# A change to a kernel

A Trainium2 kernel in raw Bass. Each change is traced through the code before it is run; then its result is given, and at the end why.

## The inputs

From the reference program:

~~~python
D_MODEL = 1024
BATCH = 1
SEQ = 256
DEPTH = 1
HEAD_DIM = 64
QBLOCK = 128
EPS = 1e-5
SWA_HEADS = 8
SWA_KV_HEADS = 2
SWA_WINDOW = 128
DIFF_HEADS = 4
NSA_HEADS = 8
NSA_KV_HEADS = 2
CMP_BLOCK = 32
CMP_STRIDE = 16
CMP_HIDDEN = 256
SEL_BLOCK = 64
SEL_TOPN = 16
SEL_QCHUNK = 32
NSA_WINDOW = 512
BRANCH_WIDTH = 512
N_BRANCHES = 3
N_EXPERTS = 32
TOP_K = 4
D_EXPERT = D_MODEL
SWIGLU_LIMIT = 7.0
SWIGLU_ALPHA = 1.702
MOE_BLOCK = 128
A_Q = SWA_HEADS * HEAD_DIM
A_KV = SWA_KV_HEADS * HEAD_DIM
B_QK = DIFF_HEADS * 2 * HEAD_DIM
B_V = DIFF_HEADS * 2 * HEAD_DIM
C_Q = NSA_HEADS * HEAD_DIM
C_KV = NSA_KV_HEADS * HEAD_DIM
NSA_GATES = NSA_HEADS * 3
MERGE_GATES = N_BRANCHES * D_MODEL
IN_SPLITS = (A_Q, A_KV, A_KV, B_QK, B_QK, B_V, C_Q, C_KV, C_KV, C_KV, C_KV, C_KV, C_KV, NSA_GATES, MERGE_GATES)
IN_WIDTH = sum(IN_SPLITS)
DEPTH_2 = 2
GRID_W = 64
CTX_LEN = 256
N_MOD = 9
D_FF = 2816
NA_HEADS = 8
NA_HEAD_DIM = 64
NA_WIDTH = NA_HEADS * NA_HEAD_DIM
NA_KH = 8
NA_KW = 16
def setup_inputs(seed=0):
    out = dict(first_inputs(seed))
    for name, value in second_inputs(seed + 1).items():
        if name != "x":
            out[name + "_2"] = value
    return out
def setup_inputs(seed=0):
    import zlib
    import numpy as np
    out = dict(_drawn_inputs(seed))
    spreads = {}
    factors = {'b_in': 3.574,
     'sinks': 7.095,
     'diff_lambda': 5.343,
     'cmp_pos': 5.94,
     'cmp_b1': 8.0,
     'cmp_b2': 8.0,
     'router_b': 3.652,
     'exp_b1': 8.0,
     'exp_b2': 8.0,
     'mod_b_2': 3.183,
     'norm_g_2': 3.962,
     'na_rpb_2': 8.0,
     'final_g_2': 2.865}
    for name, (base, spread) in spreads.items():
        noise = np.random.default_rng([zlib.crc32(name.encode()), seed]).standard_normal(out[name].shape)
        drawn = base * np.exp(spread * noise) if base else spread * noise
        out[name] = jnp.asarray(drawn.astype(out[name].dtype))
    for name, factor in factors.items():
        out[name] = (out[name] * factor).astype(out[name].dtype)
    return out
~~~

## The kernel

This version passes the check below. Parts that the changes do not touch are left out, as marked.

~~~python
from contextlib import ExitStack
import numpy as np
import concourse.bass as bass
from concourse import mybir
ALU = mybir.AluOpType
ACT = mybir.ActivationFunctionType
F32 = mybir.dt.float32
F32R = mybir.dt.float32r
BF16 = mybir.dt.bfloat16
I32 = mybir.dt.int32
AX_X = mybir.AxisListType.X
P = 128
D = 1024
T = 256
DC = D // P
TB = T // P
EPS1, EPS2 = 1e-5, 1e-6
# ... lines 18 to 39 left out
CONV_ORDER = (1, 2, 0)
# ... lines 41 to 44 left out
VECS = [
    ("c", DC), ("mod_b", 6 * DC), ("norm1", DC), ("norm2", DC), ("b_in", Z_ALL), ("final1", DC),
    ("exp_b1", N_EXPERTS * 2 * DC), ("cmp_pos", 2 * 16), ("cmp_b1", 4),
    ("cmp_b2k", 1), ("cmp_b2v", HD), ("cmp_w2", 4 * P), ("sinks", 8), ("lambda", 4 * HD), ("subln", P),
# ... lines 49 to 57 left out
CONSTS = [("ident", P), ("ones", P), ("before", P), ("iota", P), ("col_mask", GRID_W),
          ("cmp_bias", 2 * 16), ("cmp_valid", 2 * 16), ("fold", CAP)]
CONST_AT = {}
_at = 0
for _name, _width in CONSTS:
# ... lines 63 to 75 stand in the diff
MOE_UNITS = ("gate0", "up0", "gate0_turn", "gate1", "up0_turn", "up1", "gate1_turn", "up1_turn", "down0",
             "gather0", "down1", "gather1", "result", "resultb")
MOE_PLACES = (0, 1, 2, 3, 2, 1, 0, 2, 3, 1, 1, 0, 3, 2)
MU = {name: n for n, name in enumerate(MOE_UNITS)}
TURN_UNITS, TURN_SLOTS, TURN_SIGNALS = len(MOE_UNITS), len(MOE_SLOTS), 18
# ... lines 81 to 87 left out
MOE_RELEASE = [("units", MU[("gate0", "up0", "gate1", "up1", "down0", "down1")[j // 4]] + 1) if j % 4 == 3
               else ("slots", j // 4 * 3 + j % 4 + 1) for j in range(TURN_SLOTS)]
OVER_RELEASE = [("units", (0, 1, 4)[j // 4] + 1) if j % 4 == 3 else ("slots", j // 4 * 3 + j % 4 + 1)
# ... lines 91 to 93 left out
def mods_ending(lo, hi):
    return [6 + s // 4 for s in range(lo, hi) if s % 4 == 3]
class Plan:
    def __init__(self):
        self.units, self.n_units = {}, 0
# ... lines 99 to 102 left out
        self.place, self.landing, self.before = [], [], []
# ... lines 104 to 106 left out
        self.mods_after = {}
# ... lines 108 to 116 left out
    def unit(self, name, n=1):
        self.units[name] = self.n_units
        self.n_units += n
# ... lines 120 to 122 left out
    def gemm(self, name, tensor, index, k_chunks, col0, cols, n_units, mods_every=0, mods_end=0, split=False):
        self.unit(name, n_units)
        self.slots[name] = []
        before = self.n_mod_slots
        for k in range(0, k_chunks, 2):
            self.slots[name].append(len(self.stream))
            if k + 2 < k_chunks:
                self.n_slot_signals += 1
                self.released[len(self.stream)] = ("slots", self.n_slot_signals)
            else:
                self.released[len(self.stream)] = ("units", self.n_units)
            if split:
                self.split_no[len(self.stream)] = len(self.split_at)
                self.split_at.append(len(self.stream))
            self.stream.append((tensor, index, k, 2, col0, cols))
            self.since_mods += 1
            if self.n_mod_slots < 4 * mods_end and self.since_mods >= mods_every:
                self.mod_slots(1)
                self.since_mods = 0
        self.mods_after[name] = [n for n in range(len(MODS)) if before < 4 * n + 4 <= self.n_mod_slots]
        for n in self.mods_after[name]:
            self.unit(mod_unit(n))
    def piece(self, name, z):
        self.unit(name)
        self.slots[name] = len(self.stream)
        self.released[len(self.stream)] = ("units", self.n_units)
        self.stream.append(("w_in", 0, 0, DC, z * P, 2 * P))
    def mod_slots(self, n):
        for _ in range(n):
            block_, layer, g, _ = MODS[self.n_mod_slots // 4]
# ... lines 153 to 157 left out
def make_plan():
# ... lines 159 to 163 left out
    for n, (c0, nc_) in enumerate(Z_PASSES):
        p.gemm(f"z{n}", "w_in", 0, DC, c0 * P, nc_ * P, 2, mods_every=1, mods_end=5)
# ... lines 166 to 169 left out
    for s in range(4):
        p.released[p.slots["cmp_w1"] + s] = ("units", p.n_units)
# ... lines 172 to 181 left out
    for s in range(len(ATT)):
        p.unit(f"turn{s}")
        if s + 1 < len(ATT):
            p.unit(f"scores{s + 1}")
        p.mod_slots(ATT_MOD_SLOTS[s + 1] - ATT_MOD_SLOTS[s])
        p.unit(f"out{s}")
        if s in PIECE_STEPS:
# ... lines 189 to 196 stand in the diff
    p.unit("norm1")
    p.unit("h_turn", 2)
    p.unit("logits")
    p.unit("positions")
    p.unit("gate_turn")
    p.unit("bias_sum", 2)
    p.pads = []
    while p.n_units % 4 != 2:
# ... lines 205 to 210 left out
    p.moe_unit, p.moe_slot, p.moe_signals = p.n_units, len(p.stream), p.n_slot_signals
    assert p.moe_unit % 4 == 0
    p.n_units += TURN_UNITS * PAIRS + len(OVER_UNITS)
    p.stream += [None] * (TURN_SLOTS * PAIRS + OVER_SLOTS)
    p.n_slot_signals += TURN_SIGNALS * PAIRS + OVER_SIGNALS
    for j in range(OVER_SLOTS):
        kind, n = OVER_RELEASE[j]
        base = p.moe_unit + TURN_UNITS * PAIRS if kind == "units" else p.moe_signals + TURN_SIGNALS * PAIRS
        p.released[len(p.stream) - OVER_SLOTS + j] = (kind, base + n)
    p.placed()
    p.after_moe = p.n_units
    p.n_units = p.moe_unit + 4 * max(MOE_USES)
    p.unit("norm2")
    for e, (f, _) in enumerate(FFNS):
# ... lines 225 to 227 left out
        for ab in range(2):
            for n, (c0, nc_) in enumerate(FFN_PASSES):
                p.gemm(f"ffn{e}_{'ab'[ab]}{n}", "ffn_w13", f, DC, ab * FF + c0 * P, nc_ * P, 2,
# ... lines 231 to 233 left out
        p.gemm(f"ffn{e}_out", "ffn_w2", f, FC, 0, D, 2, mods_every=2, mods_end=len(MODS), split=True)
        assert e < 3 or p.n_mod_slots == 4 * len(MODS)
        if e == 1:
            p.gemm("even_qk", "even_w_in", 0, DC, 0, D, 2, split=True)
            p.unit("norm6")
            p.gemm("even_vu", "even_w_in", 0, DC, D, D, 2, split=True)
            p.gemm("even_ctx", "even_w_in", 0, DC, 512, D, 2, split=True)
# ... lines 241 to 250 left out
            p.gemm("even_out", "even_w_out", 0, DC, 0, D, 2)
        if e == 3:
            p.unit("norm9")
            for n in CONV_ORDER:
                p.gemm(f"conv{n}", "conv_w_in", 0, DC, n * D, D, 2, split=True)
            p.gemm("conv_out", "conv_w_out", 0, DC, 0, D, 2)
# ... lines 257 to 259 left out
def mod_buffers():
    at, holder, buffers, earlier = 0, [None] * MOD_SUMS, [], []
    for n, (_, _, _, conds) in enumerate(MODS):
# ... lines 263 to 271 left out
PLAN = make_plan()
U = PLAN.units
# ... lines 274 to 293 left out
    return sum(len(square_parts(m)) for m in range(n))
class Steps:
    def __init__(self, eng, sem):
        self.eng, self.sem, self.n, self.per_turn, self.turn, self.first = eng, sem, 0, 0, None, 0
# ... lines 298 to 302 left out
    def link(self, ins):
        self.done(ins)
        self.settle()
# ... lines 306 to 310 left out
def build(nc, ins, out):
    with ExitStack() as ctx:
# ... lines 313 to 315 left out
        def sem(name):
            if name not in sems:
                sems[name] = ctx.enter_context(nc.semaphore(name))
            return sems[name]
# ... lines 320 to 334 left out
        stats = sb("stats", [P, 4, len(ATT), 4])
        small = sb("small", [P, 704])
# ... lines 337 to 339 left out
        arena = sb("arena", [P, ARENA])
        psum = ctx.enter_context(nc.psum_tensor("psum", [P, 4, 1024], F32))
        def vec(name, *dims):
            at, width = VEC_AT[name]
            v = vecs[:, at:at + width]
            return v
# ... lines 346 to 348 left out
        ident, ones, before = const("ident"), const("ones"), const("before")
        def area(at, *dims):
            n = int(np.prod(dims))
            assert at + n <= ARENA, (at, n)
            v = arena[:, at:at + n]
            if len(dims) == 2:
                v = v.rearrange("p (a b) -> p a b", a=dims[0])
            if len(dims) == 3:
                v = v.rearrange("p (a b c) -> p a b c", a=dims[0], b=dims[1])
            return v
        zT = area(0, 29, T)
        vnat = area(7424, TB, 7 * P)
        alibi_full = area(9216, 1024).bitcast(BF16).rearrange("p (h k) -> p h k", h=8)
        alibi_near = area(10240, 1024).bitcast(BF16).rearrange("p (h k) -> p h k", h=8)
        o_nat = area(13312, TB, 3, 512)
        probs = area(16384, 2, 1024)
        probsT = area(18432, 1024)
        blocks = area(13312, 2, 16 * 32)
        cmpP = area(14336, TB * 8, 16)
# ... lines 368 to 375 stand in the diff
        at = 4096
        for name, n in (("h_nat_high", TB * D), ("h_nat_low", TB * D), ("xg", 2 * DC * 2 * CAP),
                        ("hid0", DC * 2 * CAP), ("hid1", DC * 2 * CAP), ("gate", DC * CAP), ("up", DC * CAP),
                        ("glu", DC * CAP), ("gate_rows", D), ("up_rows", D), ("y_rows0", D), ("y_rows1", D),
# ... lines 380 to 383 left out
        def moe_buf(key, a=None):
            at_, n = moe[key]
            return area(at_, n) if a is None else area(at_, a, n // a)
        gateT, b2_rows = moe_buf("selT0"), moe_buf("y_rows0")
        hm = area(4096, FC, T)
        rpb = area(15360, TB * 8, T)
        z2q, z2k, z2v, z2u = area(4096, 4, T), area(5120, 4, 2 * T), area(7168, 4, 2 * T), area(9216, 4, T)
        vnat2 = area(10240, 4, 512)
        pool_band = area(12288, TB, 4, T)
        cat = area(7168, DC, T)
        na_probs = area(0, 2, 512)
        na_probsT = area(1024, 1024)
        pool_mapped = area(2048, TB, 512)
        na_o = area(3072, TB, 512)
        ctx_scaled = area(10240, DC, T)
        conv_c, conv_y = area(6144, DC, T), area(8192, DC, T)
        conv_z = area(10240, DC, T + 2)
# ... lines 401 to 418 left out
        psum_full = sem("psum_full")
        psum_free = [sem(f"psum_free{i}") for i in range(4)]
        dve_steps = sem("dve_steps")
        def unit(u):
            return psum[:, u % 4, :]
        def open_unit(pe, u, turn=None, per_turn=0, free=None):
            n = u // 4
            if turn is not None:
                pe.wait_ge((free or psum_free)[u % 4], turn * (per_turn // 4) + n)
            elif n:
                pe.wait_ge((free or psum_free)[u % 4], n)
        def await_unit(eng, u, turn=None, per_turn=0, full=None):
            eng.wait_ge(full or psum_full, u + 1 if turn is None else turn * per_turn + (u + 1))
        def await_freed(eng, u, turn=None, per_turn=0, free=None):
            n = u // 4 + 1
            eng.wait_ge((free or psum_free)[u % 4], n if turn is None else turn * (per_turn // 4) + n)
        def await_slot(pe, s):
            pe.wait_ge(landed[PLAN.place[s]], 16 * PLAN.landing[s])
        def await_release(eng, s):
            kind, n = PLAN.released[s]
            eng.wait_ge({"slots": slots_used, "units": psum_full, "mods": sem("mod_slots_used")}[kind], n)
# ... lines 440 to 460 left out
        class Turn:
# ... lines 462 to 474 left out
            def unit(self, name):
                return psum[:, self.place(name), :]
            def await_unit(self, eng, name):
                eng.wait_ge(self.full, self.full_base + (self.number(name) + 1))
            def await_freed(self, eng, name):
                eng.wait_ge(self.free[self.place(name)], self.free_base[self.place(name)] + (self.use(name) + 1))
            def open_unit(self, eng, name):
                eng.wait_ge(self.free[self.place(name)], self.free_base[self.place(name)] + self.use(name))
            def free_unit(self, ins_, name):
                ins_.then_inc(self.free[self.place(name)], 1)
            def await_used(self, eng, j):
                kind, n = MOE_RELEASE[j % TURN_SLOTS]
# ... lines 487 to 535 left out
        def _(sp):
# ... lines 537 to 563 left out
        def _(pool):
# ... lines 565 to 572 left out
        def _(act):
# ... lines 574 to 576 left out
            act.activation(cs[:, :], vec("c"), ACT.Silu).then_inc(sem("cond_ready"), 1)
            act.activation(cs2[:, :, :], vec("cond2").rearrange("p (k s) -> p k s", s=2), ACT.Silu).then_inc(
                sem("cond_ready"), 1)
            def norm(n, src, squares):
                if n in NORM_AFTER:
                    name = NORM_AFTER[n]
                    for part in SINGLES_LAST:
                        some = slice(part[0], part[-1] + 1)
# ... lines 585 to 589 left out
                        act.activation(squares[:, some, :], src[:, some, :], ACT.Square).then_inc(
# ... lines 591 to 594 left out
                act.activation(rstd[:, 1, :], rstd[:, 0, :], ACT.Sqrt).then_inc(sem("root_ready"), 1)
# ... lines 596 to 602 left out
            for b in range(TB):
# ... lines 604 to 606 left out
                act.activation(small[:, 24 * b:24 * b + 24], unit(u)[:, 7 * P:7 * P + 24],
                               ACT.Sigmoid).then_inc(psum_free[u % 4], 1)
            def piece(name, z, dst):
                u = U[name]
                await_unit(act, u)
                for j in range(2):
                    last = act.activation(dst[:, j, :], unit(u)[:, j * T:(j + 1) * T], ACT.Identity,
                                          bias=vec("b_in")[:, z + j:z + j + 1])
# ... lines 615 to 638 left out
            def exps(s):
                kind, blk, g = ATT[s]
                kw = P * (blk + 1)
# ... lines 642 to 648 left out
                if kind == "swa":
                    act.activation(stats[:, 3, s, :], stats[:, 3, s, :], ACT.Exp).then_inc(sem("sink_exp"), 1)
            def turned(s):
                kind, blk, g = ATT[s]
                u = U[f"turn{s}"]
                n = 4 * (blk + 1) * P
                await_unit(act, u)
                act.activation(probsT[:, 0:n], unit(u)[:, 0:n], ACT.Copy).then_inc(psum_free[u % 4], 1)
            exps(0)
            for s in range(len(ATT)):
# ... lines 659 to 678 stand in the diff
            act.dma_start(b2_rows[0:N_EXPERTS, :], ins["exp_b2"]).then_inc(sem("b2_landed"), 16)
            for k in range(DC):
                if k % 2 == 0:
                    act.wait_ge(sem("h1_whole"), k // 2 + 1)
                last = act.activation(hT[:, k, :], hT[:, k, :], ACT.Identity, bias=mod1[:, 3, k:k + 1])
# ... lines 684 to 795 left out
            act.activation(rstd[:, 1, :], rstd[:, 0, :], ACT.Sqrt).then_inc(sem("root_ready"), 1)
            act.activation(small[:, T:2 * T], small[:, 0:T], ACT.Sqrt).then_inc(sem("root_ready"), 1)
# ... lines 798 to 831 left out
            for r in range(ROWS):
                half, blk = r % 2, r // 2
# ... lines 834 to 904 left out
            split_h(10)
            ffn(4)
            norm(11, xT[:, :, :], hT[:, :, :])
        @block.tensor
# ... lines 909 to 917 stand in the diff
                    for j in js:
                        mm = pe.matmul(unit(u0 + j // 4)[:, (j % 4) * T:(j % 4 + 1) * T],
                                       w[:, k % 2, (c0 + j) * P:(c0 + j + 1) * P], rhs(k),
                                       start=(k == 0 and j % 2 == 0), stop=(k == k_chunks - 1),
                                       skip_group_check=True)
                        if k == k_chunks - 1 and (j % 4 == 3 or j == n - 1):
                            mm.then_inc(psum_full, 1)
                    if k % 2 == 1 and k != k_chunks - 1 and js[-1] == n - 1:
                        mm.then_inc(slots_used, 1)
                    return mm
                def await_parts(k):
                    if k % 2 == 0:
# ... lines 930 to 937 stand in the diff
                    await_parts(k)
                    products(k, range(4))
                if halves_last:
                    for j in range(4, n):
                        for k in range(together, k_chunks):
                            mm = products(k, (j,))
                        if j == 5:
                            mm.then_inc(sem("columns_done"), 1)
            def split_gemm(name, k_chunks, n_chunks, high, low, parts_ready=None, halves_last=False, between=None,
                           high_ready=None):
                slots, u0 = PLAN.slots[name], U[name]
                def products(k, js, high_first=None):
                    s = slots[k // 2]
                    wh, wl = high_ap(PLAN.split_no[s], n_chunks * P), low_ap(s, n_chunks * P)
                    def product(j, w, h, first=False, stop=False):
                        return pe.matmul(unit(u0 + j // 4)[:, (j % 4) * T:(j % 4 + 1) * T],
                                         w[:, k % 2, j * P:(j + 1) * P], h[:, k, :], start=first, stop=stop,
                                         skip_group_check=True)
                    last = k == k_chunks - 1
                    if high_first:
                        for j in js:
                            product(j, wh, high, first=k == 0 and j % 2 == 0)
                            product(j, wl, high)
                        high_first()
                        for j in js:
                            mm = product(j, wh, low)
                    else:
                        for j in js:
                            product(j, wh, high, first=k == 0 and j % 2 == 0)
                            product(j, wh, low)
                            mm = product(j, wl, high, stop=last)
                    if last and js[-1] in (3, n_chunks - 1):
                        mm.then_inc(psum_full, 1)
                    elif js[-1] == n_chunks - 1 and k % 2 == 1:
                        mm.then_inc(slots_used, 1)
                    return mm
                def await_parts(k):
                    if k % 2 == 0:
                        pe.wait_ge(sem("w_split"), PLAN.split_no[slots[k // 2]] + 1)
                    if parts_ready:
                        parts_ready(k)
                halves = range(4), range(4, n_chunks)
                for half in range(2):
                    open_unit(pe, u0 + half)
                    for k in range(2):
                        if half == 0 and k == 0 and high_ready:
                            pe.wait_ge(sem("w_split"), PLAN.split_no[slots[0]] + 1)
                            high_ready()
                            products(0, halves[0], lambda: parts_ready(0))
                            continue
                        if half == 0:
                            await_parts(k)
                        products(k, halves[half])
                if between:
                    between()
                together = k_chunks - 4 if halves_last else k_chunks
                for k in range(2, together):
                    await_parts(k)
                    for half in range(2):
                        products(k, halves[half])
                for k in range(together, k_chunks):
                    await_parts(k)
                    products(k, halves[0])
                if halves_last:
                    for j in halves[1]:
                        for k in range(together, k_chunks):
# ... lines 1004 to 1117 left out
            for b in range(TB):
                u = U["cmp_turn"] + b
                open_unit(pe, u)
# ... lines 1121 to 1123 left out
            def scores(s):
                kind, blk, g = ATT[s]
                u = U[f"scores{s}"]
                rows = slice(64 * g, 64 * g + 64)
                open_unit(pe, u)
                for j in range(4):
                    qz, kz = {"swa": (Z_QA + j, Z_KA), "slc": (Z_QC + j, Z_KSL), "win": (Z_QC + j, Z_KWN),
                              "diff": (Z_QB + j, Z_KB + j)}[kind]
                    mm = pe.matmul(unit(u)[:, j * T:j * T + P * (blk + 1)], zT[rows, qz, blk * P:(blk + 1) * P],
                                   zT[rows, kz, 0:P * (blk + 1)], start=True, stop=True)
                mm.then_inc(psum_full, 1)
            def turn(s):
                kind, blk, g = ATT[s]
                nb = blk + 1
                u = U[f"turn{s}"]
                await_freed(pe, U[f"scores{s}"])
                open_unit(pe, u)
# ... lines 1141 to 1145 left out
            def apply(s):
                kind, blk, g = ATT[s]
                nb = blk + 1
                await_freed(pe, U[f"turn{s}"])
                u = U[f"out{s}"]
                open_unit(pe, u)
                dv = P if kind == "diff" else HD
                for j in range(4):
                    col = {"swa": HD * g, "slc": 5 * P + HD * g, "win": 6 * P + HD * g, "diff": P * (1 + j)}[kind]
# ... lines 1155 to 1160 left out
            open_unit(pe, u)
# ... lines 1162 to 1172 left out
            for s in range(len(ATT)):
                turn(s)
                if s + 1 < len(ATT):
                    scores(s + 1)
                apply(s)
                if s in PIECE_STEPS:
# ... lines 1179 to 1199 stand in the diff
            for b in range(TB):
                open_unit(pe, U["h_turn"] + b)
            for k in range(DC):
                if k % 2 == 0:
                    pe.wait_ge(sem("h1_parts"), k // 2 + 1)
# ... lines 1205 to 1209 left out
            open_unit(pe, u)
# ... lines 1211 to 1218 left out
            open_unit(pe, u)
# ... lines 1220 to 1227 left out
            open_unit(pe, u)
# ... lines 1229 to 1233 left out
            for k in range(DC):
                u = U["bias_sum"] + k // 4
                if k % 4 == 0:
                    open_unit(pe, u)
# ... lines 1238 to 1241 left out
            for name in PLAN.pads:
                open_unit(pe, U[name])
# ... lines 1244 to 1256 left out
            for half in range(2):
                open_unit(pe, U["gather"] + half)
                gather(unit(U["gather"] + half), half).then_inc(psum_full, 1)
            pe.wait_ge(sem("xg_ready"), 2)
            for half in range(2):
                pe.sem_inc(psum_free[2 + half], 1)
            def experts(c, last=False, over=False):
# ... lines 1264 to 1313 left out
                def gather_taken(half):
                    pe.wait_ge(sem("xg_ready" + c.x), c.gathers * 2 + (half + 3))
                    pe.sem_inc(c.free[MOE_PLACES[MU[f"gather{half}"]]], 1)
# ... lines 1317 to 1343 left out
            with pe.If(most > CAP):
                for q in range(4):
                    pe.wait_ge(psum_free[q], PLAN.moe_unit // 4 + MOE_USES[q])
                pe.sem_inc(full_x, TURN_UNITS)
                pe.sem_inc(used_x, TURN_SIGNALS)
                def before_pairs(r):
# ... lines 1350 to 1354 left out
                    for half in range(2):
                        pe.sem_inc(free_x[2 + half], 1)
# ... lines 1357 to 1359 left out
            for q in range(4):
                if MOE_USES[q] < max(MOE_USES):
                    pe.sem_inc(psum_free[q], max(MOE_USES) - MOE_USES[q])
            def results_added():
                pe.wait_ge(sem("x_ready"), 2)
                pe.sem_inc(psum_full, U["norm2"] - PLAN.after_moe)
            norm(2, hT, results_added)
            def ffn(e, normed, norm_between=None):
# ... lines 1368 to 1374 left out
                split_gemm(f"ffn{e}_out", FC, DC, m_high, m_low,
                           lambda k: k % 4 or pe.wait_ge(sem("ffn_hidden"), 6 * e + k // 4 + 1), halves_last=True,
# ... lines 1377 to 1383 left out
            def na_scores(s):
                blk, pair = NA_STEPS[s]
# ... lines 1386 to 1425 left out
            for s in range(len(NA_STEPS)):
                if s + 1 < len(NA_STEPS):
                    na_scores(s + 1)
                blk, pair = NA_STEPS[s]
# ... lines 1430 to 1461 left out
            for n in CONV_ORDER:
                first = n == CONV_ORDER[0]
                split_gemm(f"conv{n}", DC, DC, h_high, h_low, after_norm(9) if first else None,
                           halves_last=n == CONV_ORDER[-1], high_ready=first_high(9) if first else None)
            gemm("conv_out", DC, DC, [(lambda k: conv_y[:, k, :], 0, DC)],
                 lambda k: pe.wait_ge(sem("conv_ready"), k // 2 + 1), halves_last=True)
# ... lines 1468 to 1471 left out
        def _(dve):
            steps = Steps(dve, dve_steps)
            link = steps.link
            def wide(v, n):
                return v[:, :, None].broadcast_to([v.shape[0], v.shape[1], n])
# ... lines 1477 to 1480 left out
            def finish(ins_, u, done):
                free(ins_, u)
                await_freed(dve, u)
                dve.sem_inc(sem(done), 1)
            dve.wait_ge(sem("vecs_landed"), 16)
            dve.wait_ge(sem("cond_ready"), 2)
            def mod_slot(i):
# ... lines 1488 to 1510 left out
                if pair == 3:
                    dve.sem_inc(sem("mod_partials"), 1)
            def modulation(n):
                block_, layer, g, conds = MODS[n]
                u = U[mod_unit(n)]
                await_unit(dve, u)
                if block_ == 1:
                    free(dve.tensor_tensor(mod1[:, g, :], unit(u)[:, 0:DC], vec("mod_b")[:, g * DC:(g + 1) * DC],
                                           ALU.add), u)
                    if g in (1, 4):
                        await_freed(dve, u)
                        link(dve.scalar_tensor_tensor(mod1[:, g, :], mod1[:, g, :], 1.0,
                                                      vec("norm1" if g == 1 else "norm2"), ALU.add, ALU.mult))
                    return
                m = mod2[:, layer, g, :, 0:conds]
                at = (layer * N_MOD + g) * DC
                free(dve.tensor_tensor(m, unit(u)[:, 0:conds * DC].rearrange("p (k s) -> p k s", s=conds),
                                       wide(vec("mod_b2")[:, at:at + DC], conds), ALU.add), u)
                if g % 3 == 1:
                    await_freed(dve, u)
                    at = (layer * 3 + g // 3) * DC
                    link(dve.scalar_tensor_tensor(m, m, 1.0, wide(vec("norm_g2")[:, at:at + DC], conds), ALU.add,
                                                  ALU.mult))
                if g in (2, 8):
                    await_freed(dve, u)
                    link(dve.tensor_scalar(m, m, 0.5, None, ALU.mult))
# ... lines 1537 to 1551 left out
            def parts(n, src, dst, scale, shift):
# ... lines 1553 to 1557 left out
                if n in (1, N_NORMS - 1):
                    for some in PAIRS_OF:
                        scaled(some).then_inc(sem("h1_whole" if n == 1 else "y_parts"), 1)
                    return
                for part, some in enumerate(SINGLES_FIRST):
                    scaled(some).then_inc(sem("h_whole"), 1)
# ... lines 1564 to 1573 left out
            dve.tensor_reduce(small[:, 410:412], lp[:, 0::2, :], AX_X, ALU.add).then_inc(sem("lambda_dots"), 1)
# ... lines 1575 to 1586 left out
            link(dve.tensor_scalar(vec("subln"), vec("subln"), 1.0 - LAM_INIT, None, ALU.mult))
# ... lines 1588 to 1612 left out
            dve.tensor_tensor(small[:, 192:196], unit(u)[:, 30:128:32], vec("cmp_b1"), ALU.add).then_inc(
# ... lines 1614 to 1632 left out
            link(dve.tensor_reduce(small[:, 360:376], cp, AX_X, ALU.max))
            dve.tensor_tensor(cp, cp, wide(small[:, 360:376], NCMP), ALU.subtract).then_inc(sem("cmp_shifted"), 1)
            dve.wait_ge(sem("cmp_exp"), 1)
            link(dve.tensor_reduce(small[:, 376:392], cp, AX_X, ALU.add))
            link(dve.reciprocal(small[:, 376:392], small[:, 376:392]))
            link(dve.tensor_tensor(cp, cp, wide(small[:, 376:392], NCMP), ALU.mult))
            for b in range(TB):
                cv = const("cmp_valid")[:, None, 16 * b:16 * b + NCMP].broadcast_to([P, 8, NCMP])
# ... lines 1641 to 1647 left out
            for b in range(TB):
                await_freed(dve, U["vnat"] + b)
                gates = small[:, 24 * b:24 * b + 24].rearrange("p (h r) -> p h r", h=8)
                last = dve.tensor_tensor(o_nat[:, b, 2, :].rearrange("p (h d) -> p h d", h=8),
                                         unit(u)[:, 512 * b:512 * b + 512].rearrange("p (h d) -> p h d", h=8),
                                         gates[:, :, 0:1].broadcast_to([P, 8, HD]), ALU.mult)
            free(last, u)
            modulation(5)
            dve.wait_ge(sem("alibi_landed"), 32)
            def soft(s):
                kind, blk, g = ATT[s]
                kw = P * (blk + 1)
                u = U[f"scores{s}"]
                table = alibi_near if kind == "swa" else alibi_full
                table = table[:, 1::2, T - kw:T] if kind == "diff" else table[:, 4 * g:4 * g + 4, T - kw:T]
# ... lines 1663 to 1665 left out
                link(dve.tensor_reduce(stats[:, 0, s, :], sc, AX_X, ALU.max))
                if kind == "swa":
                    sinks = vec("sinks")[:, 4 * g:4 * g + 4]
# ... lines 1669 to 1672 left out
            tmp = rstd[:, :, :].rearrange("p a t -> p (a t)")
            def attended(s):
                kind, blk, g = ATT[s]
                u = U[f"out{s}"]
                await_freed(dve, U[f"scores{s}"])
                if kind == "swa":
                    dve.wait_ge(sem("sink_exp"), [a[0] for a in ATT[:s + 1]].count("swa"))
                    link(dve.tensor_tensor(stats[:, 2, s, :], stats[:, 2, s, :], stats[:, 3, s, :], ALU.add))
                link(dve.reciprocal(stats[:, 2, s, :], stats[:, 2, s, :]))
                if kind in ("slc", "win"):
                    gates = small[:, 24 * blk:24 * blk + 24].rearrange("p (h r) -> p h r", h=8)
                    br = 1 if kind == "slc" else 2
                    link(dve.tensor_tensor(stats[:, 2, s, :, None], stats[:, 2, s, :, None],
                                           gates[:, 4 * g:4 * g + 4, br:br + 1], ALU.mult))
                if kind == "diff" and g == 1:
                    link(dve.tensor_scalar(stats[:, 2, s, :], stats[:, 2, s, :], lam, None, ALU.mult))
                dv = P if kind == "diff" else HD
                branch = {"swa": 0, "diff": 1, "slc": 2, "win": 2}[kind]
                at = 0 if kind == "diff" else 256 * g
                dst = o_nat[:, blk, branch, at:at + 4 * dv]
                adds = kind in ("slc", "win") or (kind == "diff" and g == 1)
                await_unit(dve, u)
                to = tmp[:, 0:4 * dv] if adds else dst
                free(dve.tensor_tensor(to.rearrange("p (h d) -> p h d", h=4), chunks(u, 4, dv),
                                       wide(stats[:, 2, s, :], dv), ALU.mult), u)
# ... lines 1698 to 1703 stand in the diff
                    soft(s + 1)
                if s:
                    for n in mods_ending(*ATT_MOD_SLOTS[s - 1:s + 1]):
                        modulation(n)
# ... lines 1708 to 1734 stand in the diff
                    u = U[f"branch{br}"] + half
                    gate = gm[:, br * DC + 4 * half:br * DC + 4 * half + 4, :]
                    dst = merged[:, 4 * half:4 * half + 4, :]
                    dve.wait_ge(sem("merge_gates"), br + 1)
                    await_unit(dve, u)
                    if br == 0:
                        free(dve.tensor_tensor(dst, chunks(u), gate, ALU.mult), u)
                        await_freed(dve, u)
                    else:
# ... lines 1744 to 1753 stand in the diff
                    u = u0 + k // 4
                    if k in (0, DC - 2):
                        await_unit(dve, u)
                    elif k == 4:
                        dve.wait_ge(sem("columns_done"), before + 1)
# ... lines 1759 to 1765 left out
            mods_of("w_out")
            finish(*add_to(xT, "w_out", mod1[:, 2, :]), "x_ready")
            norm(1, xT[:, :, :], hT[:, :, :], mod1[:, 4, :], mod1[:, 3, :], EPS1)
# ... lines 1769 to 1780 left out
            for b in range(TB):
                last = dve.tensor_tensor(vals[:, 36 * b:36 * b + E], unit(u)[:, E * b:E * b + E], vec("router_b"),
# ... lines 1783 to 1802 left out
            link(dve.tensor_reduce(total, gate.rearrange("p (b e) -> p b e", b=TB), AX_X, ALU.add))
            link(dve.reciprocal(total, total))
            link(dve.tensor_tensor(gate2[:, :, 0:E], gate.rearrange("p (b e) -> p b e", b=TB), wide(total, E), ALU.mult))
            dve.sem_inc(sem("gates_ready"), 1)
# ... lines 1807 to 1939 left out
            with dve.If(most > CAP):
                for q in range(4):
                    dve.sem_inc(free_x[q], 1)
# ... lines 1943 to 1968 left out
            dve.sem_inc(sem("x_ready"), 1)
# ... lines 1970 to 1989 left out
            dve.sem_inc(sem("both_sums"), 1)
# ... lines 1991 to 2047 left out
            def na_soft(s):
                blk, pair = NA_STEPS[s]
# ... lines 2050 to 2064 left out
            for s in range(len(NA_STEPS)):
                if s + 1 < len(NA_STEPS):
                    na_soft(s + 1)
                blk, pair = NA_STEPS[s]
# ... lines 2069 to 2103 left out
            for part in range(DC // 2):
# ... lines 2105 to 2111 left out
                if part % 2 == 1:
                    dve.wait_ge(sem("conv_ready"), part + 1)
                    dve.sem_inc(psum_free[u % 4], 1)
# ... lines 2115 to 2150 left out
def kernel(**inputs):
# ... lines 2152 to 2174 left out
    vec = {
# ... lines 2176 to 2214 left out
~~~

## The check

Each version is built for the chip and then run in the instruction-level simulator with its race detector on. The run must end, and the outputs must be finite and agree with the reference within bounds. A version can fail by a data race, a semaphore race, a deadlock, NaN or inf, wrong values, a read of memory that it has not written, or a refusal by the build. The simulator fills memory that was never written with NaN and refuses most reads of bytes that still belong to an earlier tile. The race detector takes semaphore waits and drains, with what follows from them, as order. Queue order serves between TensorE's matmuls and transposes, except in the row-tile case below; on another engine it does not order a compute instruction's write after an earlier compute instruction's read, whatever the distance. It also counts as data races, when nothing orders them, two engines on one PSUM bank and 32-partition quadrant, reads included; two matmuls from different row tiles of one tiling mode into one bank and quadrant; and two Pool instructions in which different Q7 cores both read or both write the same 16 partitions, the cores being counted from each operand's start partition. A wait on an engine's compute instruction covers its earlier compute instructions. Most reads of SBUF or PSUM bytes last written under another tensor's name are refused, padding included.

## Change 1, to the kernel above

~~~diff
--- before.py
+++ after.py
@@ -63,13 +63,14 @@
     CONST_AT[_name] = (_at, _width)
     _at += _width
 CONST_COLS = _at
-ATT = [(kind, blk, g) for kind in ("swa", "slc", "win", "diff") for blk in range(TB) for g in range(2)]
+ATT = [(kind, blk, g) for kind in ("swa", "diff", "slc", "win") for blk in range(TB) for g in range(2)]
 NA_STEPS = [(blk, pair) for blk in range(TB) for pair in range(4)]
 MODS = [(1, 0, g, 1) for g in range(6)] + [(2, layer, g, 2 if (layer, g) < (0, 5) else 1)
                                            for layer in range(2) for g in range(N_MOD)]
 MOD_SUMS = 3
-ATT_MOD_SLOTS = [4 * s // len(ATT) for s in range(len(ATT) + 1)]
-L1_MODS = 6 + 3
+ATT_MOD_SLOTS = [4 * min(s, 12) // 12 for s in range(len(ATT) + 1)]
+L1_MODS = 6 + 2
+SUBLN_STEP = 8
 PIECE_STEPS = [s for s in range(len(ATT)) if s % 4 != 3]
 MOE_SLOTS = [("exp_w1", e, k, half) for e in range(2) for half in range(2) for k in range(0, DC, 2)] + \
             [("exp_w2", e, k, 0) for e in range(2) for k in range(0, DC, 2)]
@@ -189,8 +190,11 @@
             p.piece(f"mpiece{PIECE_STEPS.index(s)}", Z_MERGE + 2 * PIECE_STEPS.index(s))
         for n in mods_ending(*ATT_MOD_SLOTS[s:s + 2]):
             p.unit(mod_unit(n))
-    p.unit("branch_turn", 3)
+    p.unit("branch_turn0")
+    p.unit("branch_turn1")
     for b in range(3):
+        if b == 1:
+            p.unit("branch_turn2")
         p.gemm(f"branch{b}", "w_branch", b, 4, 0, D, 2, mods_every=1, mods_end=L1_MODS)
     p.gemm("w_out", "w_out", 0, DC, 0, D, 2, mods_every=1, mods_end=L1_MODS)
     assert p.n_mod_slots == 4 * L1_MODS
@@ -368,8 +372,8 @@
         cmpPT = area(16384, 2048)
         gm = ring[:, RING1:RING, :].rearrange("p s (c t) -> p (s c) t", t=T)
         oT = area(9216, 12, T)
-        merged = area(13312, DC, T)
-        merge_tmp = area(15360, 4, T)
+        merged = area(4096, DC, T)
+        merge_tmp = area(6144, 4, T)
         cT = area(0, DC, T)
         acc = area(2048, DC, T)
         moe = {}
@@ -659,20 +663,21 @@
                 turned(s)
                 if s + 1 < len(ATT):
                     exps(s + 1)
+                if s == SUBLN_STEP + 1:
+                    act.wait_ge(sem("subln_mean"), 1)
+                    act.activation(small[:, 400:408], small[:, 400:408], ACT.Sqrt).then_inc(sem("subln_root"), 1)
                 if s in PIECE_STEPS:
                     n = PIECE_STEPS.index(s)
                     piece(f"mpiece{n}", Z_MERGE + 2 * n, gm[:, 2 * n:2 * n + 2, :])
-            for b in range(3):
-                await_freed(act, U[f"mpiece{4 * b + 3}"])
-                some = gm[:, b * DC:(b + 1) * DC, :]
-                act.activation(some, some, ACT.Sigmoid).then_inc(sem("merge_gates"), 1)
-            act.wait_ge(sem("subln_mean"), 1)
-            act.activation(small[:, 400:408], small[:, 400:408], ACT.Sqrt).then_inc(sem("subln_root"), 1)
-            for b in range(3):
-                u = U["branch_turn"] + b
+            for b in (0, 1, 2):
+                u = U[f"branch_turn{b}"]
                 await_unit(act, u)
                 act.activation(oT[:, 4 * b:4 * b + 4, :], unit(u).rearrange("p (c t) -> p c t", c=4),
                                ACT.Copy).then_inc(psum_free[u % 4], 1)
+                for g in ((), (0,), (1, 2))[b]:
+                    await_freed(act, U[f"mpiece{4 * g + 3}"])
+                    some = gm[:, g * DC:(g + 1) * DC, :]
+                    act.activation(some, some, ACT.Sigmoid).then_inc(sem("merge_gates"), 1)
             norm(1, xT[:, :, :], hT[:, :, :])
             act.wait_ge(sem("x_ready"), 1)
             act.dma_start(cT, ins["ctxT"].rearrange("(k p) t -> p k t", p=P)).then_inc(sem("ctx_landed"), 16)
@@ -909,9 +914,6 @@
         def _(pe):
             def gemm(name, k_chunks, n_chunks, operands, parts_ready=None, halves_last=False):
                 slots, u0 = PLAN.slots[name], U[name]
-                n_units = sum(-(-n // 4) for _, _, n in operands)
-                for u in range(n_units):
-                    open_unit(pe, u0 + u)
                 (rhs, c0, n), = operands
                 def products(k, js):
                     w = slot_ap(slots[k // 2], 2, n_chunks * P)
@@ -930,8 +932,13 @@
                         if parts_ready:
                             parts_ready(k)
                         await_slot(pe, slots[k // 2])
-                together = k_chunks - 4 if halves_last else k_chunks
-                for k in range(together):
+                await_parts(0)
+                for half in range(2):
+                    open_unit(pe, u0 + half)
+                    for k in range(2):
+                        products(k, range(4 * half, min(4 * half + 4, n)))
+                together = max(k_chunks - 4, 2) if halves_last else k_chunks
+                for k in range(2, together):
                     await_parts(k)
                     products(k, range(n))
                 for k in range(together, k_chunks):
@@ -1179,21 +1186,25 @@
                     piece(f"mpiece{PIECE_STEPS.index(s)}")
                 for n in mods_ending(*ATT_MOD_SLOTS[s:s + 2]):
                     mod_sum(n)
-            pe.wait_ge(sem("branches_ready"), 1)
-            for br in range(3):
-                u = U["branch_turn"] + br
+            def branch_turned(br):
+                pe.wait_ge(sem("branches_ready"), 2 if br == 2 else 1)
+                u = U[f"branch_turn{br}"]
                 open_unit(pe, u)
                 for c in range(4):
                     for b in range(TB):
                         mm = pe.transpose(unit(u)[:, c * T + b * P:c * T + (b + 1) * P],
                                           o_nat[:, b, br, c * P:(c + 1) * P], ident)
                 mm.then_inc(psum_full, 1)
+            branch_turned(0)
+            branch_turned(1)
             for br in range(3):
-                await_freed(pe, U["branch_turn"] + br)
+                if br == 1:
+                    branch_turned(2)
+                await_freed(pe, U[f"branch_turn{br}"])
                 gemm(f"branch{br}", 4, DC, [(lambda k, br=br: oT[:, 4 * br + k, :], 0, DC)])
                 mod_sums_of(f"branch{br}")
-            pe.wait_ge(sem("merged_ready"), 1)
-            gemm("w_out", DC, DC, [(lambda k: merged[:, k, :], 0, DC)], halves_last=True)
+            gemm("w_out", DC, DC, [(lambda k: merged[:, k, :], 0, DC)],
+                 lambda k: pe.wait_ge(sem("merged_ready"), k // 4 + 1), halves_last=True)
             mod_sums_of("w_out")
             norm(1, hT)
             rw = vec("router_w").rearrange("p (k e) -> p k e", k=DC)
@@ -1698,6 +1709,21 @@
                 if adds:
                     await_freed(dve, u)
                     link(dve.tensor_tensor(dst, dst, to, ALU.add))
+            def subln_mean():
+                for b in range(TB):
+                    link(dve.tensor_tensor(tmp, o_nat[:, b, 1, :], o_nat[:, b, 1, :], ALU.mult))
+                    link(dve.tensor_reduce(small[:, 400 + 4 * b:404 + 4 * b], tmp.rearrange("p (h d) -> p h d", h=4),
+                                           AX_X, ALU.add))
+                dve.tensor_scalar(small[:, 400:408], small[:, 400:408], 1.0 / P, EPS1, ALU.mult, ALU.add).then_inc(
+                    sem("subln_mean"), 1)
+            def subln_scale():
+                dve.wait_ge(sem("subln_root"), 1)
+                link(dve.reciprocal(small[:, 400:408], small[:, 400:408]))
+                for b in range(TB):
+                    ob = o_nat[:, b, 1, :].rearrange("p (h d) -> p h d", h=4)
+                    link(dve.tensor_tensor(ob, ob, wide(small[:, 400 + 4 * b:404 + 4 * b], P), ALU.mult))
+                    last = dve.tensor_tensor(ob, ob, vec("subln")[:, None, :].broadcast_to([P, 4, P]), ALU.mult)
+                last.then_inc(sem("branches_ready"), 1)
             soft(0)
             for s in range(len(ATT)):
                 if s + 1 < len(ATT):
@@ -1708,27 +1734,15 @@
                 for i in range(*ATT_MOD_SLOTS[s:s + 2]):
                     mod_slot(24 + i)
                 attended(s)
-            for n in mods_ending(*ATT_MOD_SLOTS[-2:]):
-                modulation(n)
-            for b in range(TB):
-                link(dve.tensor_tensor(tmp, o_nat[:, b, 1, :], o_nat[:, b, 1, :], ALU.mult))
-                link(dve.tensor_reduce(small[:, 400 + 4 * b:404 + 4 * b], tmp.rearrange("p (h d) -> p h d", h=4),
-                                       AX_X, ALU.add))
-            dve.tensor_scalar(small[:, 400:408], small[:, 400:408], 1.0 / P, EPS1, ALU.mult, ALU.add).then_inc(
-                sem("subln_mean"), 1)
-            dve.wait_ge(sem("subln_root"), 1)
-            link(dve.reciprocal(small[:, 400:408], small[:, 400:408]))
-            for b in range(TB):
-                ob = o_nat[:, b, 1, :].rearrange("p (h d) -> p h d", h=4)
-                link(dve.tensor_tensor(ob, ob, wide(small[:, 400 + 4 * b:404 + 4 * b], P), ALU.mult))
-                last = dve.tensor_tensor(ob, ob, vec("subln")[:, None, :].broadcast_to([P, 4, P]), ALU.mult)
-            last.then_inc(sem("branches_ready"), 1)
+                if s == SUBLN_STEP:
+                    subln_mean()
+                if s == SUBLN_STEP + 2:
+                    subln_scale()
+            dve.sem_inc(sem("branches_ready"), 1)
             def mods_of(name):
                 for i, s in enumerate(PLAN.mod_at):
                     if PLAN.slots[name][0] < s <= PLAN.slots[name][-1] + 1:
                         mod_slot(i)
-                for n in PLAN.mods_after[name]:
-                    modulation(n)
             for br in range(3):
                 mods_of(f"branch{br}")
                 for half in range(2):
@@ -1744,10 +1758,13 @@
                         free(dve.tensor_tensor(merge_tmp, chunks(u), gate, ALU.mult), u)
                         await_freed(dve, u)
                         last = dve.tensor_tensor(dst, dst, merge_tmp, ALU.add)
-                        if (br, half) == (2, 1):
+                        if br == 2:
                             last.then_inc(sem("merged_ready"), 1)
+                            dve.wait_ge(sem("merged_ready"), half + 1)
                         else:
                             link(last)
+                for n in PLAN.mods_after[f"branch{br}"]:
+                    modulation(n)
             def add_to(dst, name, gate):
                 u0, before = U[name], ADDS.index(name)
                 for k in range(DC):
~~~

### Trace

**Step 1. Hunks in order.**
- `ATT`: diff moves from steps 12-15 to steps 4-7, slc to 8-11, win to 12-15.
- `ATT_MOD_SLOTS`, `L1_MODS` 9 to 8: where modulation slots and units stand; `SUBLN_STEP` = 8: where the subln work stands.
- Plan: `branch_turn2` becomes a unit between branch0 and branch1.
- `merged` moves to 4096-6144 and `merge_tmp` to 6144-7168.
- ACT: the subln root moves to step 9; turned copies and gate sigmoids interleave.
- PE `gemm`: units open per half, and k = 0, 1 run half by half.
- PE: `branch_turned`; `branches_ready` gets two levels; w_out waits `merged_ready` at `k // 4 + 1`.
- DVE: `subln_mean` and `subln_scale` run inside the loop; `mods_of` loses `modulation`; `merged_ready` is incremented per half.

**Step 2. Attention modulation.** `4 * min(s, 12) // 12` gives 0,0,0,1,1,1,2,2,2,3,3,3,4,4,4,4,4. Slot 3 is in the range of s = 11, so the plan and PE place modulation 6 after step 11, and DVE runs `modulation(6)` at s = 12 through `ATT_MOD_SLOTS[11:13]`. Is the removed tail call missed? `ATT_MOD_SLOTS[-2:]` is (4, 4), so it would do nothing.

**Step 3. Branch modulation.** Slots stand at 28 after attention. Each branch gemm has two k pairs: branch0 takes 28, 29 and branch1 takes 30, 31. The total is 32 = 4·8, which meets the assert. `mods_after["branch1"]` is [7]; branch2 and w_out have none. Removing the call from `mods_of` therefore loses nothing for `w_out`, and the branch loop calls `modulation(7)` after branch1's merge. Any other callers of `mods_of` would be in lines not shown. Modulation 8 moves to the FFN passes; their arguments are partly left out.

**Step 4. Units.** With X = `branch_turn0`: turn1 is X+1, branch0 X+2 and X+3, turn2 X+4, branch1 X+5 and X+6, modulation 7 X+7, branch2 X+8 and X+9, w_out X+10 and X+11. PE issues turns 0 and 1, gemm 0, turn 2, gemm 1, mod sum, gemm 2, w_out, which matches. Turn 2 opens after X is freed by ACT's first copy. w_out's second half opens after X+7, freed by `modulation(7)`, which DVE reaches before branch2's merge. Its partials are complete with `mods_of("branch1")`, before that merge. No cycle appears.

**Step 5. ACT gates.** b = 0 copies turn 0. b = 1 copies turn 1, then runs the sigmoid of g = 0. b = 2 copies turn 2, then g = 1, 2. DVE at br = 0 waits `merge_gates` 1, which needs only turn 1, issued before gemm 0. At br = 1 it waits 2, needing turn 2, which PE issues after gemm 0. Gemm 0's banks need units X-2 and X-1, the last turn and out units, not the merge. Each sigmoid waits for `mpiece3`, 7 or 11 to be freed, which covers ACT's own writes of those chunks.

**Step 6. Subln in the loop.** Diff ends at step 7. At s = 8, after `attended(8)`, the sum uses `tmp`. `attended(8)` also used `tmp`, and its reading add is under `link`. Both operations per b are linked, so the second square does not overtake the first reduce. `small[:, 400:408]` goes to ACT through `subln_mean`. ACT waits at s = 9 after `exps(10)`; DVE gives the mean in iteration 8, needing nothing later from ACT. DVE waits `subln_root` in iteration 10, after `attended(10)`; ACT gave the root before `turned(10)`. This cannot lock. The scaled `subln` vector is linked before `soft(0)` as printed; part of the lambda code is left out.

**Step 7. branches_ready.** Level 1 comes from the last subln product. It covers the earlier swa writes (steps 0-3) and the b = 0 product. Level 2 is a bare `dve.sem_inc`. Could it fire before the last write to o_nat? Step 15 is win, so `adds` is true and the last write is `link(dve.tensor_tensor(dst, dst, to, ALU.add))`, which settles. The trap of a sequencer increment running ahead of its engine is closed.

**Step 8. Memory aliases.** `oT` starts at 9216, over `alibi_full`. ACT's first copy could now precede the end of DVE's work, but ACT has passed `exps(15)`, which consumes the result of `soft(15)`, the last reader of the table. `merged` and `merge_tmp` end at 7168, inside `zT` (0-7424). The last reads are PE's `scores(15)`; DVE writes after `await_unit` of branch0, a later PE instruction. `vnat` begins at 7424, clear of them. `o_nat` branch 2 is no longer under `merged`, so a late turn 2 reads intact data. `h_nat_high` and `h_nat_low` share 4096-8192 but are produced from `h_turn`, after w_out and the norm. `cT` and `acc` stop at 4096.

**Step 9. gemm.** For n = 8: half 0 runs k = 0 over j 0-3, then k = 1; half 1 runs j 4-7. `start` is at k = 0 and even j, clearing a 2 KiB bank holding j and j+1. As the PSUM page of the Trainium skill states, the odd j then overwrites where bits are clear. No other start reaches that bank. `slots_used` fires at k = 1 only where `js[-1] == n - 1`, once, in half 1. For n = 5, `range(4, 5)` works. Skipping `await_parts(1)` matters not, since its body is under `k % 2 == 0`. With `halves_last`, k = 2, 3 follow, then 4-7 per half.

**Step 10. w_out and the ring.** k = 0-3 read merged chunks 0-3, guarded by level 1; k = 4 waits level 2. DVE's `wait_ge(merged_ready, half + 1)` replaces `link`, so `merge_tmp` is read before its reuse. One worry remains: `gm` lies in the ring, and its half 1 gates of br = 2 may still be read when w_out's first slots are released. Whether SP loads over `gm` at all, and behind which wait, is in lines left out, so it cannot be shown either way. Final w_out units still imply level 2.

**Step 11. Weighing.** No printed line gives a fault. The riskiest new access is w_out's early read of `merged`, closed by `pe.wait_ge(sem("merged_ready"), k // 4 + 1)`; the unclosed residue is a possible reload of `gm`'s ring slots and the unseen modulation plan. The forecast is a pass, with a data race as the likeliest alternative.

Verdict before the run: it passes the check (chance of passing: 70 in 100).

### Result

The version passed the check. It also gave the right result on a Trainium2 chip.

## Why change 1 passed

A near version failed with a data race:

~~~text
RaceCondition: Single-core race (core 0)
WRITE(arena) without proper synchronization with prior op READ(arena) which is PE instruction #935, but this WRITE is only synchronized with PE instructions through #934.
Prior Instruction I-4422 :  PE Matmult wait:S[psum_free2]>=22 out=[dt.float32@psum_set+2048:[[4096, 128], [1, 128]]] in=[dt.float32@consts_set:[[704, 128], [1, 128]], dt.float32@arena_set+14336:[[19456, 128], [1, 128]]] start_tensor_calc=True stop_tensor_calc=True is_transpose=True tile_size=(128, 128) tile_position=(0, 0) 
[cut]
~~~

From that version to this one:

~~~diff
--- before.py
+++ after.py
@@ -373,6 +373,6 @@
         gm = ring[:, RING1:RING, :].rearrange("p s (c t) -> p (s c) t", t=T)
         oT = area(9216, 12, T)
-        merged = area(13312, DC, T)
-        merge_tmp = area(15360, 4, T)
+        merged = area(4096, DC, T)
+        merge_tmp = area(6144, 4, T)
         cT = area(0, DC, T)
         acc = area(2048, DC, T)
~~~

The easiest place to break is the late third turn. `branch_turned(2)` now runs after the branch0 gemm, so PE still has to read branch 2 of `o_nat` (13312 to 16384) when DVE starts to merge branch0. For branch0, DVE waits for `merge_gates` and `await_unit(dve, u)`, and neither covers a transpose issued after that gemm.

What keeps it right is `merged = area(4096, DC, T)` with `merge_tmp = area(6144, 4, T)`. They occupy 4096 to 7168, inside `zT` (0 to 7424). Its last printed attention read, `scores(15)`, precedes the branch0 gemm on PE, so the unit wait covers it.

The near version kept `merged` at 13312. The message names a PE transpose reading arena+14336, and 13312 + 2·512 = 14336 is `o_nat[:, 0, 2, 0:P]`, the first transpose of turn 2. The write is ordered only through #934, and the read is #935. The message does not print the write. Likely it is the br == 0, half 1 product, whose destination is 14336 to 15360 and whose wait ends at the last branch0 matmul.

In the kernel before the change, the same addresses were safe because all three turns preceded the first branch gemm. The deciding rule is the check's: semaphore waits and what follows from them give the order. The values come from the code and the message.

The trace in hindsight. The forecast was right. Step 8 decided it: "`o_nat` branch 2 is no longer under `merged`, so a late turn 2 reads intact data". That is the hazard the near version shows, and the same step checks the new home against `zT`. Step 11 ranks w_out's early read of `merged` as the riskiest access, while the near run shows the overlap of step 8 to be a real one. Steps 3 and 10 rested on left-out lines: other callers of `mods_of`, the FFN modulation arguments, and whether ring slots load over `gm`. The pass shows the detector met no race there, but the printed lines still do not show whether ring slots load over `gm`.

To carry over. When a read is moved behind a gemm, check every buffer that shares its bytes: a writer that waits only for that gemm's result is not ordered after the read, so the buffers must be disjoint or the wait must cover the read.
